# A change to a kernel

A Trainium2 kernel in Tile. Each change is traced through the code before it is run; then its result is given, and at the end why.

## The reference

~~~python
import math
import jax, jax.numpy as jnp
from jax import lax
import numpy as np
D_MODEL = 1024
BATCH = 1
SEQ = 2048
DEPTH = 2
N_MEM = 256
BLOCK_Q = 128
MIX_WIDTH = D_MODEL
MEM_WIDTH = D_MODEL // 4
MAIN_WIDTH = MIX_WIDTH - MEM_WIDTH
MEM_HEADS = 4
MEM_DIM = MEM_WIDTH // MEM_HEADS
MLA_V = 64
MLA_HEADS = MAIN_WIDTH // MLA_V
MLA_NOPE = 64
MLA_ROPE = 32
MLA_QK = MLA_NOPE + MLA_ROPE
Q_LORA = 384
KV_LORA = 256
ROPE_THETA = 10000.0
MAX_POS_OFFSET = 4096
FOX_DIM = 64
FOX_HEADS = MAIN_WIDTH // FOX_DIM
EPS = 1e-6
N_A = (DEPTH + 1) // 2
N_B = DEPTH // 2
A_IN = Q_LORA + KV_LORA + MLA_ROPE + MEM_WIDTH + MIX_WIDTH
B_IN = 3 * MAIN_WIDTH + FOX_HEADS + MEM_WIDTH + MIX_WIDTH
kernel_name = "hybrid_mla_fox_memory_trunk"
def rms_norm(x, g):
    xf = x.astype(jnp.float32)
    y = xf * lax.rsqrt(jnp.mean(xf * xf, axis=-1, keepdims=True) + EPS)
    return (y * g.astype(jnp.float32)).astype(x.dtype)
def split_cols(a, sizes):
    idx = np.cumsum(sizes)[:-1].tolist()
    return jnp.split(a, idx, axis=-1)
def rope(x, pos):
    half = x.shape[-1] // 2
    inv = ROPE_THETA ** (-jnp.arange(half, dtype=jnp.float32) / half)
    ang = pos.astype(jnp.float32)[..., None] * inv
    if x.ndim == 4:
        ang = ang[:, :, None, :]
    cos, sin = jnp.cos(ang), jnp.sin(ang)
    x1 = x[..., :half].astype(jnp.float32)
    x2 = x[..., half:].astype(jnp.float32)
    return jnp.concatenate([x1 * cos - x2 * sin, x2 * cos + x1 * sin], axis=-1).astype(x.dtype)
def causal_block_attention(q, k, v, scale, log_f_cum=None):
    B, S, H, Dk = q.shape
    nb = S // BLOCK_Q
    qb = q.reshape(B, nb, BLOCK_Q, H, Dk).swapaxes(0, 1)
    blk = jnp.arange(nb)
    key_pos = jnp.arange(S)
    if log_f_cum is not None:
        f_t = log_f_cum.transpose(0, 2, 1)
        fb = jnp.moveaxis(f_t.reshape(B, H, nb, BLOCK_Q), 2, 0)
        xs = (blk, qb, fb)
    else:
        xs = (blk, qb)
    def one_block(args):
        i, q_i = args[0], args[1]
        s = jnp.einsum('bqhd,bkhd->bhqk', q_i, k,
                       preferred_element_type=jnp.float32) * scale
        if log_f_cum is not None:
            s = s + (args[2][..., None].astype(jnp.float32) - f_t[:, :, None, :].astype(jnp.float32))
        q_pos = i * BLOCK_Q + jnp.arange(BLOCK_Q)
        mask = key_pos[None, :] <= q_pos[:, None]
        s = jnp.where(mask, s, -jnp.inf)
        p = jax.nn.softmax(s, axis=-1)
        return jnp.einsum('bhqk,bkhd->bqhd', p.astype(v.dtype), v)
    out = lax.map(one_block, xs)
    return out.swapaxes(0, 1).reshape(B, S, H, v.shape[-1])
def memory_attention(q, k, v):
    s = jnp.einsum('bshd,bmhd->bhsm', q, k,
                   preferred_element_type=jnp.float32) * (MEM_DIM ** -0.5)
    p = jax.nn.softmax(s, axis=-1)
    return jnp.einsum('bhsm,bmhd->bshd', p.astype(v.dtype), v)
def mla_mixer(c_q, c_kv, k_r, pos, q_norm, kv_norm, w_q_up, w_kv_up):
    B, S, _ = c_q.shape
    q = (rms_norm(c_q, q_norm) @ w_q_up).reshape(B, S, MLA_HEADS, MLA_QK)
    q_nope, q_rope = q[..., :MLA_NOPE], rope(q[..., MLA_NOPE:], pos)
    kv = (rms_norm(c_kv, kv_norm) @ w_kv_up).reshape(B, S, MLA_HEADS, MLA_NOPE + MLA_V)
    k_nope, v = kv[..., :MLA_NOPE], kv[..., MLA_NOPE:]
    k_rope = jnp.broadcast_to(rope(k_r, pos)[:, :, None, :], (B, S, MLA_HEADS, MLA_ROPE))
    qf = jnp.concatenate([q_nope, q_rope], axis=-1)
    kf = jnp.concatenate([k_nope, k_rope], axis=-1)
    out = causal_block_attention(qf, kf, v, MLA_QK ** -0.5)
    return out.reshape(B, S, MAIN_WIDTH)
def fox_mixer(q, k, v, f_logit, b_f):
    B, S, _ = q.shape
    log_f = jax.nn.log_sigmoid(f_logit.astype(jnp.float32) + b_f.astype(jnp.float32))
    log_f_cum = jnp.cumsum(log_f, axis=1)
    qh = q.reshape(B, S, FOX_HEADS, FOX_DIM)
    kh = k.reshape(B, S, FOX_HEADS, FOX_DIM)
    vh = v.reshape(B, S, FOX_HEADS, FOX_DIM)
    out = causal_block_attention(qh, kh, vh, FOX_DIM ** -0.5, log_f_cum)
    return out.reshape(B, S, MAIN_WIDTH)
def setup_inputs(seed: int = 0) -> dict:
    key = jax.random.key(seed)
    ks = jax.random.split(key, 16)
    f32 = jnp.float32
    def nrm(k, shape, fan_in):
        return jax.random.normal(k, shape, f32) * (fan_in ** -0.5)
    def gain(k, shape):
        return 1.0 + 0.01 * jax.random.normal(k, shape, f32)
    x = jax.random.normal(ks[0], (BATCH, SEQ, D_MODEL), f32)
    mem = jax.random.normal(ks[1], (BATCH, N_MEM, D_MODEL), f32)
    positions = (jax.random.randint(ks[2], (BATCH, 1), 0, MAX_POS_OFFSET, dtype=jnp.int32)
                 + jnp.arange(SEQ, dtype=jnp.int32)[None, :])
    return {
        "x": x,
        "mem": mem,
        "positions": positions,
        "norm_pre": gain(ks[3], (DEPTH, D_MODEL)),
        "norm_post": gain(ks[4], (DEPTH, D_MODEL)),
        "mem_norm": gain(ks[5], (D_MODEL,)),
        "w_mem_kv": nrm(ks[6], (DEPTH, D_MODEL, 2 * MEM_WIDTH), D_MODEL),
        "w_out": nrm(ks[7], (DEPTH, MIX_WIDTH, D_MODEL), MIX_WIDTH),
        "w_in_a": nrm(ks[8], (N_A, D_MODEL, A_IN), D_MODEL),
        "q_norm_a": gain(ks[9], (N_A, Q_LORA)),
        "kv_norm_a": gain(ks[10], (N_A, KV_LORA)),
        "w_q_up_a": nrm(ks[11], (N_A, Q_LORA, MLA_HEADS * MLA_QK), Q_LORA),
        "w_kv_up_a": nrm(ks[12], (N_A, KV_LORA, MLA_HEADS * (MLA_NOPE + MLA_V)), KV_LORA),
        "w_in_b": nrm(ks[13], (N_B, D_MODEL, B_IN), D_MODEL),
        "b_f": jax.random.uniform(ks[14], (N_B, FOX_HEADS), f32, 1.0, 4.0),
    }
def reference(x, mem, positions, norm_pre, norm_post, mem_norm, w_mem_kv, w_out,
              w_in_a, q_norm_a, kv_norm_a, w_q_up_a, w_kv_up_a, w_in_b, b_f):
    B, S, _ = x.shape
    M = mem.shape[1]
    mem_n = rms_norm(mem, mem_norm)
    h = x
    for i in range(DEPTH):
        j = i // 2
        hn = rms_norm(h, norm_pre[i])
        mkv = (mem_n @ w_mem_kv[i]).reshape(M, 2, MEM_HEADS, MEM_DIM) if False else \
            (mem_n @ w_mem_kv[i]).reshape(B, M, 2, MEM_HEADS, MEM_DIM)
        k_m, v_m = mkv[:, :, 0], mkv[:, :, 1]
        if i % 2 == 0:
            proj = hn @ w_in_a[j]
            c_q, c_kv, k_r, q_m, gate = split_cols(
                proj, [Q_LORA, KV_LORA, MLA_ROPE, MEM_WIDTH, MIX_WIDTH])
            main = mla_mixer(c_q, c_kv, k_r, positions, q_norm_a[j], kv_norm_a[j],
                             w_q_up_a[j], w_kv_up_a[j])
        else:
            proj = hn @ w_in_b[j]
            q, k, v, f_logit, q_m, gate = split_cols(
                proj, [MAIN_WIDTH, MAIN_WIDTH, MAIN_WIDTH, FOX_HEADS, MEM_WIDTH, MIX_WIDTH])
            main = fox_mixer(q, k, v, f_logit, b_f[j])
        mem_out = memory_attention(q_m.reshape(B, S, MEM_HEADS, MEM_DIM), k_m, v_m)
        y = jnp.concatenate([main, mem_out.reshape(B, S, MEM_WIDTH)], axis=-1) * jax.nn.silu(gate)
        h = h + rms_norm(y @ w_out[i], norm_post[i])
    return h
_drawn_inputs = setup_inputs
def setup_inputs(seed=0):
    import zlib
    import numpy as np
    out = dict(_drawn_inputs(seed))
    spreads = {}
    factors = {'norm_pre': 3.072,
     'norm_post': 5.169,
     'mem_norm': 6.571,
     'q_norm_a': 7.62,
     'kv_norm_a': 4.515}
    for name, (base, spread) in spreads.items():
        noise = np.random.default_rng([zlib.crc32(name.encode()), seed]).standard_normal(out[name].shape)
        drawn = base * np.exp(spread * noise) if base else spread * noise
        out[name] = __import__('jax').numpy.asarray(drawn.astype(out[name].dtype))
    for name, factor in factors.items():
        out[name] = (out[name] * factor).astype(out[name].dtype)
    return out
~~~

## The kernel

This version passes the check below. Parts that the changes do not touch are left out, as marked.

~~~python
import math
from contextlib import ExitStack
import numpy as np
import concourse.bass as bass
import concourse.bass_isa as bass_isa
import concourse.tile as tile
from concourse import mybir
from concourse._compat import with_exitstack
F32 = mybir.dt.float32
F32R = mybir.dt.float32r
F16 = mybir.dt.float16
BF16 = mybir.dt.bfloat16
I32 = mybir.dt.int32
AF = mybir.ActivationFunctionType
ALU = mybir.AluOpType
AX = mybir.AxisListType
PSUM = bass.MemoryType.PSUM
DRAM = bass.MemoryType.DRAM
P = 128
D = 1024
S = 2048
NT = S // P
KC = D // P
G = 512
NG = S // G
HEADS = 12
DH = 64
NOPE = 64
ROPE = 32
QK = NOPE + ROPE
QL = 384
KVL = 256
NMEM = 256
MEMW = 256
# ... lines 35 to 40 stand in the diff
B_Q, B_K, B_V, B_F, B_QM, B_GATE = 0, 768, 1536, 2304, 2316, 2572
class Trunk:
    def __init__(self, tc, ins, out):
        self.tc, self.nc, self.i, self.out = tc, tc.nc, ins, out
        self.alt = 0
    def hi(self, eng, out, in_, scale=1.0):
        nc = self.nc
        if eng == "act":
            nc.scalar.activation(out, in_, AF.Copy, scale=scale)
        elif eng == "dve":
            if isinstance(scale, float) and scale == 1.0:
                nc.vector.tensor_copy(out, in_)
            else:
                nc.vector.tensor_scalar(out, in_, scale, None, op0=ALU.mult)
        else:
            nc.gpsimd.tensor_scalar(out, in_, scale, 0.0, op0=ALU.mult, op1=ALU.add)
    def lo(self, eng, out, in_, hi, scale=1.0):
        nc = self.nc
        e = nc.vector if eng == "dve" else nc.gpsimd
        if hi.dtype == F32R:
            hi = hi.bitcast(F32)
        if isinstance(scale, float) and scale == 1.0:
            e.tensor_tensor(out=out, in0=in_, in1=hi, op=ALU.subtract)
        else:
            e.scalar_tensor_tensor(out=out, in0=in_, scalar=scale, in1=hi, op0=ALU.mult, op1=ALU.subtract)
    def evac(self, out, in_):
        self.alt ^= 1
        if self.alt:
            self.nc.scalar.activation(out, in_, AF.Copy)
        else:
            self.nc.vector.tensor_copy(out, in_)
    def rstd(self, pool, ssq, n, width, bufs=None):
        nc = self.nc
        v = pool.tile([P, width], F32, name="rs_v", tag="rs_v", bufs=bufs)
        s = pool.tile([P, width], F32, name="rs_s", tag="rs_s", bufs=bufs)
        r = pool.tile([P, width], F32, name="rs_r", tag="rs_r", bufs=bufs)
        t = pool.tile([P, width], F32, name="rs_t", tag="rs_t", bufs=bufs)
        o = pool.tile([P, width], F32, name="rs_o", tag="rs_o", bufs=bufs)
        nc.vector.tensor_scalar(v, ssq, 1.0 / n, EPS, op0=ALU.mult, op1=ALU.add)
        nc.scalar.activation(s, v, AF.Sqrt)
        nc.vector.reciprocal(r, s)
        nc.vector.tensor_tensor(out=t, in0=r, in1=r, op=ALU.mult)
        nc.vector.tensor_tensor(out=t, in0=t, in1=v, op=ALU.mult)
# ... lines 84 to 86 left out
    def mm3(self, out, pairs, start=True, stop=True):
        nc = self.nc
        n = len(pairs)
        for i, (a, b) in enumerate(pairs):
            nc.tensor.matmul(out, lhsT=a, rhs=b, start=start and i == 0, stop=stop and i == n - 1)
    def constants(self, ctx):
        tc, nc, i = self.tc, self.nc, self.i
        cp = ctx.enter_context(tc.tile_pool(name="consts", bufs=1))
# ... lines 95 to 97 left out
        nc.gpsimd.affine_select(out=idf, in_=idf, compare_op=ALU.not_equal, fill=1.0, base=0,
# ... lines 99 to 101 left out
        idb = cp.tile([P, P], BF16, name="idb")
        nc.vector.tensor_copy(idb, idf)
        mqk = cp.tile([P, P], BF16, name="mqk")
        nc.gpsimd.memset(mqk, 0.0)
        nc.gpsimd.affine_select(out=mqk, in_=mqk, compare_op=ALU.is_ge, fill=NEG, base=0,
                                pattern=[[-1, P]], channel_multiplier=1)
        mkq = cp.tile([P, P], BF16, name="mkq")
        nc.gpsimd.memset(mkq, 0.0)
        nc.gpsimd.affine_select(out=mkq, in_=mkq, compare_op=ALU.is_ge, fill=NEG, base=0,
# ... lines 111 to 113 left out
        self.idf, self.idr, self.idb, self.mqk, self.mkq, self.ones = idf, idr, idb, mqk, mkq, ones
        dp = ctx.enter_context(tc.tile_pool(name="scratch", bufs=1, space=DRAM))
# ... lines 116 to 125 left out
        self.fr = dp.tile([HEADS, 1 + 2 * NG, S], F32R, name="frd")
        self.vs = [dp.tile([S, HEADS * DH], F32, name=f"vs{l}") for l in range(2)]
        self.qms = [[dp.tile([P, S], F32, name=f"qms{l}_{c}") for c in range(2)] for l in range(2)]
        self.gs = [[dp.tile([P, S], F32, name=f"gs{l}_{c}") for c in range(KC)] for l in range(2)]
        self.kms = [[dp.tile([P, NMEM], F32, name=f"kms{l}_{c}") for c in range(2)] for l in range(2)]
# ... lines 131 to 134 left out
    def norm_t(self, pools, src, gain, hi_out, lo_out, sizes=D):
        nc = self.nc
        xp, sp, pp = pools
# ... lines 138 to 145 left out
        for half in range(2):
            pt = pp.tile([P, 4, P], F32, name="npt", tag="npt")
            for j in range(4):
                c = half * 4 + j
                nc.tensor.transpose(pt[:, j, :], xn[:, c * P:(c + 1) * P], self.idf)
            h = hi_out[:, half * 4:half * 4 + 4, :]
            self.hi("act", h, pt)
            self.lo("dve", lo_out[:, half * 4:half * 4 + 4, :], pt, h)
    def mem_kv(self):
        tc, nc, i = self.tc, self.nc, self.i
        with tc.tile_pool(name="mk", bufs=1) as mp, tc.tile_pool(name="mkx", bufs=2) as xp, \
             tc.tile_pool(name="mks", bufs=2) as sp, \
             tc.tile_pool(name="mkp", bufs=2, space=PSUM) as pp, \
             tc.tile_pool(name="mkp2", bufs=2, space=PSUM) as p2:
# ... lines 160 to 166 left out
            for l in range(2):
# ... lines 168 to 171 left out
                for c in range(KC):
                    self.hi("pool", wh[:, c, :], w[:, c, :])
                    self.lo("dve", wl[:, c, :], w[:, c, :], wh[:, c, :])
# ... lines 175 to 192 left out
    def rope_tables(self, tp, pp):
# ... lines 194 to 206 left out
        two_pi = 2.0 * math.pi
        parts, rest = [], two_pi
        for bits in (5, 13, 21):
            c = math.floor(rest * 2.0 ** bits) / 2.0 ** bits
            parts.append(c)
            rest -= c
        parts.append(float(np.float32(rest)))
        magic = 1.5 * 2.0 ** 23
        pi = float(np.nextafter(np.float32(math.pi), np.float32(0.0)))
        for g in range(NG):
# ... lines 217 to 222 left out
            for which, dst in (("cos", self.cos), ("sin", self.sin)):
# ... lines 224 to 232 left out
                if which == "cos":
                    nc.vector.tensor_scalar(r, r, math.pi / 2, None, op0=ALU.add)
# ... lines 235 to 238 left out
                else:
                    nc.scalar.activation(o, r, AF.Sin, scale=col[:, 1:2])
                nc.sync.dma_start(out=dst[:, sl], in_=o)
    def chunk_w(self, wp, wsrc, cols, eng_lo="pool"):
        nc = self.nc
        n = sum(b - a for a, b in cols)
        w = wp.tile([P, KC, P], F32, name="cw", tag="cw")
        off = 0
        for a, b in cols:
            nc.sync.dma_start(out=w[:, :, off:off + b - a], in_=wsrc[:, a:b].rearrange("(c p) n -> p c n", p=P))
            off += b - a
# ... lines 250 to 252 left out
        self.lo(eng_lo, wl[:, :, 0:n], w[:, :, 0:n], wh[:, :, 0:n])
        return wh, wl, n
    def proj_chunk(self, wp, stp, pp, wsrc, cols, hn, sink):
        wh, wl, n = self.chunk_w(wp, wsrc, cols)
        st = stp.tile([P, S], F32, name="pst", tag="pst")
        for g in range(NG):
# ... lines 259 to 271 left out
    def prologue(self, hp, src, l):
        tc, nc, i = self.tc, self.nc, self.i
        hn = []
        for g in range(NG):
            hh = hp.tile([P, KC, G], F32R, name=f"hh{g}")
            hl = hp.tile([P, KC, G], F32R, name=f"hl{g}")
            hn.append((hh, hl))
        with tc.tile_pool(name="prx", bufs=2) as xp, tc.tile_pool(name="prs", bufs=3) as sp, \
             tc.tile_pool(name="prp", bufs=3, space=PSUM) as pp, tc.tile_pool(name="prg", bufs=1) as gp:
# ... lines 281 to 287 left out
    def proj_a(self):
        tc, nc, i = self.tc, self.nc, self.i
        w = i["w_in_a"][0]
        with tc.tile_pool(name="hn", bufs=1) as hp:
            hn = self.prologue(hp, lambda t: i["x"][0, t * P:(t + 1) * P, :], 0)
            with tc.tile_pool(name="pw", bufs=2) as wp, tc.tile_pool(name="pst", bufs=2) as stp, \
                 tc.tile_pool(name="rt", bufs=1) as tp, \
                 tc.tile_pool(name="pp", bufs=6, space=PSUM) as pp:
# ... lines 296 to 318 left out
    def up_a(self):
        tc, nc, i = self.tc, self.nc, self.i
        with tc.tile_pool(name="uw", bufs=1) as up, tc.tile_pool(name="uwr", bufs=2) as rp, \
             tc.tile_pool(name="uc", bufs=2) as cpool, tc.tile_pool(name="us", bufs=2) as sp, \
             tc.tile_pool(name="ust", bufs=3) as stp, \
             tc.tile_pool(name="upp", bufs=5, space=PSUM) as pp, tc.tile_pool(name="ups", bufs=1, space=PSUM) as pss, \
             tc.tile_pool(name="upv", bufs=2, space=PSUM) as pv:
# ... lines 326 to 332 left out
            W = {}
            for nm, n, kc in (("qn", 768, 3), ("qr", 384, 3), ("qs", 384, 3), ("kn", 768, 2), ("kv", 768, 2)):
                W[nm] = [(up.tile([P, n], F32R, name=f"w{nm}h{c}"), up.tile([P, n], F32R, name=f"w{nm}l{c}"))
                         for c in range(kc)]
            hr = ROPE // 2
            for c in range(3):
                w = rp.tile([P, HEADS, QK], F32, name="uwq", tag="uw")
                nc.sync.dma_start(out=w.rearrange("p h d -> p (h d)"), in_=i["w_q_up_a"][0, c * P:(c + 1) * P, :])
                for nm, segs, d in (("qn", ((0, NOPE, 0),), NOPE), ("qr", ((NOPE, ROPE, 0),), ROPE),
                                    ("qs", ((NOPE + hr, hr, 0), (NOPE, hr, hr)), ROPE)):
                    h, lo = (x.rearrange("p (h d) -> p h d", d=d) for x in W[nm][c])
                    for a, n, o in segs:
                        self.hi("act", h[:, :, o:o + n], w[:, :, a:a + n])
                        self.lo("dve" if nm != "qs" else "pool", lo[:, :, o:o + n], w[:, :, a:a + n], h[:, :, o:o + n])
            for c in range(2):
                w = rp.tile([P, HEADS, NOPE + DH], F32, name="uwk", tag="uw")
                nc.sync.dma_start(out=w.rearrange("p h d -> p (h d)"), in_=i["w_kv_up_a"][0, c * P:(c + 1) * P, :])
                for nm, a in (("kn", 0), ("kv", NOPE)):
                    h, lo = (x.rearrange("p (h d) -> p h d", d=DH) for x in W[nm][c])
                    self.hi("pool", h, w[:, :, a:a + DH])
                    self.lo("dve", lo, w[:, :, a:a + DH], h)
            for g in range(NG):
# ... lines 355 to 360 left out
                for c in range(5):
                    self.hi("act", ch[:, c, :], c32[:, c, :], scale=gq[:, c:c + 1])
                    self.lo("dve", cl[:, c, :], c32[:, c, :], ch[:, c, :], scale=gq[:, c:c + 1])
                rs = []
                for nm, lo_c, hi_c, n in (("q", 0, 3, QL), ("k", 3, 5, KVL)):
                    acc = sp.tile([P, G], F32, name="uacc" + nm, tag="uacc" + nm, bufs=1)
                    nc.gpsimd.tensor_tensor(out=acc, in0=c32[:, lo_c, :], in1=c32[:, lo_c, :], op=ALU.mult)
                    for c in range(lo_c + 1, hi_c):
                        t = sp.tile([P, G], F32, name="usq", tag="usq")
                        nc.gpsimd.tensor_tensor(out=t, in0=c32[:, c, :], in1=c32[:, c, :], op=ALU.mult)
                        nc.gpsimd.tensor_tensor(out=acc, in0=acc, in1=t, op=ALU.add)
                    ps = pss.tile([P, G], F32, name="uss", tag="uss")
                    nc.tensor.matmul(ps, lhsT=self.ones, rhs=acc, start=True, stop=True)
                    v = self.rstd(sp, ps, n, G, bufs=1)
                    r = sp.tile([P, G], F32, name="ur" + nm, tag="ur" + nm)
                    nc.gpsimd.tensor_scalar(r, v, 1.0, 0.0, op0=ALU.mult, op1=ALU.add)
                    rs.append(r)
# ... lines 378 to 382 left out
                def up_mm(nm, m, lo_c):
                    ps = pp.tile([P, G], F32, name="upp", tag="upp")
                    prs = []
                    for c in range(len(W[nm])):
                        h, lo = W[nm][c]
                        ms = slice(m * P, (m + 1) * P)
                        prs += [(h[:, ms], ch[:, lo_c + c, :]), (h[:, ms], cl[:, lo_c + c, :]), (lo[:, ms], ch[:, lo_c + c, :])]
# ... lines 390 to 396 left out
                for m in range(3):
                    pr = up_mm("qr", m, 0)
# ... lines 399 to 411 left out
                for t in range(4):
# ... lines 413 to 418 left out
                    for n in range(2):
# ... lines 420 to 422 left out
                        for c in range(2):
                            h, lo = W["kv"][c]
                            prs += [(ch[:, 3 + c, tsl], h[:, ns]), (ch[:, 3 + c, tsl], lo[:, ns]), (cl[:, 3 + c, tsl], h[:, ns])]
                        self.mm3(ps, prs)
                        nc.scalar.activation(st[:, ns], ps, AF.Copy, scale=rt)
                    nc.sync.dma_start(out=self.vs[0][g * G + t * P:g * G + (t + 1) * P, :], in_=st)
    def proj_b(self):
# ... lines 430 to 432 left out
        with tc.tile_pool(name="hn", bufs=1) as hp, tc.tile_pool(name="fl", bufs=1) as fp:
            hn = self.prologue(hp, lambda t: self.h1[t], 1)
            fl = fp.tile([P, NT, HEADS], F32, name="flog")
            with tc.tile_pool(name="vw", bufs=2) as wp, tc.tile_pool(name="vst", bufs=3) as stp, \
                 tc.tile_pool(name="vpp", bufs=6, space=PSUM) as pp:
                for ch in range(3):
# ... lines 439 to 443 left out
                    for c in range(KC):
                        self.hi("pool", wh[:, c], wr[:, c])
                        self.lo("pool" if ch else "dve", wl[:, c], wr[:, c], wh[:, c])
# ... lines 447 to 458 left out
            with tc.tile_pool(name="pw", bufs=2) as wp, tc.tile_pool(name="pst", bufs=2) as stp, \
                 tc.tile_pool(name="ft", bufs=1) as tp, tc.tile_pool(name="pp", bufs=5, space=PSUM) as pp, \
                 tc.tile_pool(name="fpp", bufs=2, space=PSUM) as fpp:
# ... lines 462 to 471 left out
    def forget(self, tp, fpp, fl):
# ... lines 473 to 480 left out
        nc.vector.tensor_tensor(out=a, in0=a, in1=z, op=ALU.min)
        e = tp.tile([P, NT, HEADS], F32, name="fe")
        nc.scalar.activation(e, a, AF.Exp)
        nc.scalar.activation(e, e, AF.Ln, bias=1.0)
        nc.vector.tensor_scalar(z, z, 0.0, None, op0=ALU.min)
        lf = tp.tile([P, NT, HEADS], F32, name="flf")
        nc.vector.tensor_tensor(out=lf, in0=z, in1=e, op=ALU.subtract)
        cum = tp.tile([P, NT, HEADS], F32, name="fcum")
        nc.vector.memset(cum[:, 0, :], 0.0)
        for t in range(1, NT):
            nc.vector.tensor_tensor(out=cum[:, t, :], in0=cum[:, t - 1, :], in1=lf[:, t - 1, :], op=ALU.add)
        tri = tp.tile([P, P], F32, name="ftri")
        nc.gpsimd.memset(tri, 1.0)
        nc.gpsimd.affine_select(out=tri, in_=tri, compare_op=ALU.is_ge, fill=0.0, base=0,
                                pattern=[[1, P]], channel_multiplier=-1)
        F = tp.tile([HEADS, S], F32, name="fF")
        for g in range(NG):
            ps = fpp.tile([HEADS, G], F32, name="fps", tag="fps")
            for j in range(4):
                t = g * 4 + j
                o = ps[:, j * P:(j + 1) * P]
                nc.tensor.matmul(o, lhsT=lf[:, t, :], rhs=tri, start=True, stop=False)
                nc.tensor.matmul(o, lhsT=cum[:, t, :], rhs=self.ones, start=False, stop=True)
            nc.vector.tensor_copy(F[:, g * G:(g + 1) * G], ps)
        one = tp.tile([HEADS, G], F32R, name="fone")
        nc.vector.tensor_copy(one, self.ones[0:HEADS, 0:1].to_broadcast([HEADS, G]))
        for b in range(NG):
            sl = slice(b * G, (b + 1) * G)
            nc.gpsimd.dma_start(out=self.fr[:, 0, sl], in_=one)
            for g in range(NG):
                d = tp.tile([HEADS, G], F32, name="fd", tag="fd")
                nc.vector.tensor_scalar(d, F[:, sl], F[:, g * G:g * G + 1], -math.sqrt(DH), op0=ALU.subtract, op1=ALU.mult)
                dh = tp.tile([HEADS, G], F32R, name="fdh", tag="fdh", bufs=2)
                nc.vector.tensor_copy(dh, d)
                dl = tp.tile([HEADS, G], F32R, name="fdl", tag="fdl", bufs=2)
                self.lo("dve", dl, d, dh)
                nc.gpsimd.dma_start(out=self.fr[:, 1 + 2 * g, sl], in_=dh)
                nc.gpsimd.dma_start(out=self.fr[:, 2 + 2 * g, sl], in_=dl)
    def attention(self, l, y):
        tc, nc = self.tc, self.nc
        with ExitStack() as ctx:
            e = ctx.enter_context
            pools = dict(
                kr=e(tc.tile_pool(name="a_kr", bufs=1)), k=e(tc.tile_pool(name="a_k", bufs=2)),
# ... lines 525 to 531 stand in the diff
            self.ap = pools
            if l == 1:
                self.qm_t, self.qb_t = [], []
                ind = pools["c"].tile([1 + 2 * NG, NG, G], F32, name="ind")
                nc.gpsimd.memset(ind, 1.0)
                for g in range(NG):
                    for lo_b, hi_b in ((-(1 + 2 * g), 0), (0, 2 + 2 * g)):
                        cm = 1 if lo_b else -1
                        base = lo_b if lo_b else hi_b
                        nc.gpsimd.affine_select(out=ind[:, g, :], in_=ind[:, g, :], compare_op=ALU.is_ge, fill=0.0,
                                                base=base, pattern=[[0, G]], channel_multiplier=cm)
                for g in range(NG):
                    qm = pools["c"].tile([DH + 1 + 2 * NG, G], F32R, name=f"qm{g}")
                    qb = pools["c"].tile([DH + 1 + 2 * NG, G], F32R, name=f"qb{g}")
                    for t in (qm, qb):
                        nc.vector.tensor_copy(t[DH:DH + 1 + 2 * NG, :], ind[:, g, :])
                    self.qm_t.append(qm)
                    self.qb_t.append(qb)
            units = []
            for h in range(HEADS):
                st = {}
                for g in range(NG):
                    units.append(("mla" if l == 0 else "fox", h, g, st))
            for h in range(MEMH):
                st = {}
# ... lines 557 to 582 stand in the diff
        self.nk = {"mla": 4 * (g + 1), "fox": 4 * (g + 1), "mem": NMEM // P}[kind]
        self.scale = QK ** -0.5 if kind == "mla" else DH ** -0.5
        self.causal = kind != "mem"
    def load(self):
        K, nc, l, h, g, st = self.K, self.K.nc, self.l, self.h, self.g, self.st
        ap = K.ap
        sl = slice(g * G, (g + 1) * G)
        r = slice((h % 2) * DH, (h % 2) * DH + DH)
        if not st:
            self.load_head()
        if self.kind == "mla":
# ... lines 594 to 601 stand in the diff
            self.nmrow = qh[QK:QK + 1]
            self.passes = [((kh, QK + 1), (qh, QK + 1)), ((kl, QK), (qh, QK)), ((kh, QK), (ql, QK))]
            self.mx_ops = ((qh, QK), (kh, QK))
        else:
            src = K.qbs[h // 2] if self.kind == "fox" else K.qms[l][h // 2]
# ... lines 607 to 613 stand in the diff
                qb, qm = K.qb_t[g], K.qm_t[g]
                K.hi("pool", qm[0:DH], q[0:DH])
# ... lines 616 to 622 stand in the diff
            self.nmrow = qb[DH:DH + 1]
            self.passes = [((ka, P), (qa, P)), ((kb, nb), (qb, nb))]
    def load_head(self):
        K, nc, l, h, st = self.K, self.K.nc, self.l, self.h, self.st
        ap = K.ap
        r = slice((h % 2) * DH, (h % 2) * DH + DH)
        n = self.nk_all()
        if self.kind == "mla":
            kr = ap["kr"].tile([QK, S], F32, name="kraw", tag="kraw")
            nc.sync.dma_start(out=kr[0:NOPE], in_=K.ks[h // 2][r, :])
            nc.sync.dma_start(out=kr[NOPE:QK], in_=K.krs)
            kh = ap["k"].tile([QK + 1, S], F32R, name="kh", tag="kh")
            kl = ap["k"].tile([QK, S], F32R, name="kl", tag="kl")
            nc.vector.tensor_copy(kh[QK:QK + 1], K.ones[0:1, 0:1].to_broadcast([1, S]))
            for b in range(NG):
                sl = slice(b * G, (b + 1) * G)
                K.hi("pool", kh[0:QK, sl], kr[:, sl])
                K.lo("pool", kl[:, sl], kr[:, sl], kh[0:QK, sl])
            st["k"] = (kh, kl)
            vsrc = K.vs[l]
        else:
            w = n * P
            src = K.kbs[h // 2] if self.kind == "fox" else K.kms[l][h // 2]
            nb = DH + 1 + (2 * NG if self.kind == "fox" else 0)
            kr = ap["kr"].tile([P, w], F32, name="kraw", tag="kraw")
            nc.sync.dma_start(out=kr[0:DH], in_=src[r, :])
            nc.sync.dma_start(out=kr[DH:P], in_=src[r, :])
            ka = ap["k"].tile([P, w], F32R, name="kh", tag="kh")
            kb = ap["k"].tile([nb, w], F32R, name="kl", tag="kl")
            if self.kind == "fox":
                nc.gpsimd.dma_start(out=kb[DH:nb], in_=K.fr[h])
            else:
                nc.vector.tensor_copy(kb[DH:DH + 1], K.ones[0:1, 0:1].to_broadcast([1, w]))
            for b in range(max(1, w // G)):
                sl = slice(b * G, min((b + 1) * G, w))
                K.hi("pool", ka[:, sl], kr[:, sl])
                K.hi("dve", kb[0:DH, sl], kr[0:DH, sl])
                K.lo("pool", ka[DH:P, sl], kr[DH:P, sl], ka[DH:P, sl])
            st["k"] = (ka, kb)
            vsrc = K.vs[l] if self.kind == "fox" else K.vms[l]
        v = ap["v"].tile([P, n, DH], F32, name="vraw", tag="vraw")
        nc.sync.dma_start(out=v, in_=vsrc[:, h * DH:(h + 1) * DH].rearrange("(t p) d -> p t d", p=P))
        m = ap["s"].tile([P, 1], F32, name="vm", tag="vm")
        nc.vector.tensor_reduce(out=m, in_=v.rearrange("p t d -> p (t d)"), axis=AX.X, op=ALU.max, apply_absolute_value=True)
        ma = ap["s"].tile([P, 1], F32, name="vma", tag="vma")
        nc.gpsimd.partition_all_reduce(ma, m, channels=P, reduce_op=bass_isa.ReduceOp.max)
        nc.vector.tensor_scalar(ma, ma, 1.0e-30, None, op0=ALU.max)
        e = ap["s"].tile([P, 1], F32, name="ve", tag="ve")
        nc.vector.tensor_scalar(e.bitcast(I32), ma.bitcast(I32), 0x7F800000, None, op0=ALU.bitwise_and)
        sc = ap["s"].tile([P, 1], F32, name="vsc", tag="vsc")
        nc.vector.reciprocal(sc, e)
        nc.vector.tensor_scalar(sc, sc, 2.0 ** 14, None, op0=ALU.mult)
        iv = ap["s"].tile([P, 1], F32, name="viv", tag="viv")
        nc.vector.tensor_scalar(iv, e, 2.0 ** -14, None, op0=ALU.mult)
        vh = ap["v"].tile([P, n, DH + 2], F16, name="vh", tag="vh")
        vl = ap["v"].tile([P, n, DH], F16, name="vl", tag="vl")
        nc.gpsimd.memset(vh[:, :, DH:DH + 2], 1.0)
        K.hi("pool", vh[:, :, 0:DH], v, scale=sc)
        K.lo("dve", vl, v, vh[:, :, 0:DH], scale=sc)
        st["v"] = (vh, vl, iv)
    def nk_all(self):
        return NT if self.causal else NMEM // P
# ... lines 685 to 734 stand in the diff
                steps.append([(j, 0, 0, G, False), (j + 1, G, 0, G, False)])
            d = 4 * g
            steps.append([(d, 0, 0, G, True), (d + 1, G, P, G - P, True), (d + 3, 2 * G - P, 3 * P, P, True)])
            steps.append([(d + 2, 0, 2 * P, 2 * P, True)])
        else:
            steps.append([(0, 0, 0, G, False), (1, G, 0, G, False)])
# ... lines 741 to 778 stand in the diff
        vh, vl, _ = self.st["v"]
        if self.pv is None:
            self.pv = K.ap["pv"].tile([P, 4, DH + 1], F32, name="pv", tag="pv")
        for kt, off, q0, w, diag in blocks:
            for t in range(q0 // P, 4):
                o = off + t * P - q0
                for i, (p, v, n) in enumerate(((ph, vh, DH + 1), (ph, vl, DH), (pl, vh, DH + 1))):
                    nc.tensor.matmul(self.pv[:, t, 0:n], lhsT=p[:, o:o + P], rhs=v[:, kt, 0:n],
                                     start=self.first, stop=False, skip_group_check=True)
                    self.first = False
    def finish(self):
        K, nc, g, h = self.K, self.K.nc, self.g, self.h
        ap = K.ap
        iv = self.st["v"][2]
        r = ap["s"].tile([P, 4], F32, name="r4", tag="r4")
        nc.vector.reciprocal(r, self.pv[:, :, DH])
        col = (h if self.causal else HEADS + h) * DH
        nc.vector.scalar_tensor_tensor(out=self.y[:, 4 * g:4 * g + 4, col:col + DH], in0=self.pv[:, :, 0:DH], scalar=iv,
                                       in1=r[:, :, None].to_broadcast([P, 4, DH]), op0=ALU.mult, op1=ALU.mult)
def out_proj(K, l, y, resid, dst):
    tc, nc, i = K.tc, K.nc, K.i
    with tc.tile_pool(name="ow", bufs=1) as wp, tc.tile_pool(name="owr", bufs=2) as rp, \
         tc.tile_pool(name="ox", bufs=2) as xp, tc.tile_pool(name="os", bufs=3) as sp, \
         tc.tile_pool(name="opt", bufs=4, space=PSUM) as pt_, tc.tile_pool(name="opo", bufs=2, space=PSUM) as po:
        gain = wp.tile([P, D], F32, name="ogain")
        K.bcast_row(gain, i["norm_post"][l])
        W = []
        for c in range(KC):
            w = rp.tile([P, D], F32, name="ow", tag="ow")
            nc.sync.dma_start(out=w, in_=i["w_out"][l, c * P:(c + 1) * P, :])
            wh = wp.tile([P, D], F32R, name=f"owh{c}")
            wl = wp.tile([P, D], F32R, name=f"owl{c}")
            K.hi("act" if c % 2 else "dve", wh, w)
            K.lo("pool" if c % 2 else "dve", wl, w, wh)
            W.append((wh, wl))
        for t in range(NT):
            if t % 2 == 0:
                gt = xp.tile([P, KC, 2 * P], F32, name="ogt", tag="ogt")
                for c in range(KC):
                    nc.sync.dma_start(out=gt[:, c, :], in_=K.gs[l][c][:, t * P:(t + 2) * P])
            h = xp.tile([P, D], F32, name="oh", tag="oh")
            nc.sync.dma_start(out=h, in_=resid(t))
            zh = xp.tile([P, KC, P], F32R, name="ozh", tag="ozh")
            zl = xp.tile([P, KC, P], F32R, name="ozl", tag="ozl")
            for half in range(2):
                hs = slice(half * 4, half * 4 + 4)
                pt = pt_.tile([P, 4, P], F32, name="opt", tag="opt")
                for j in range(4):
                    c = half * 4 + j
# ... lines 828 to 831 left out
                K.lo("pool", zl[:, hs, :], z, zh[:, hs, :])
# ... lines 833 to 846 left out
def trunk_kernel(ctx, tc, ins, out):
    K = Trunk(tc, ins, out)
# ... lines 849 to 852 left out
    with tc.tile_pool(name="ya", bufs=1) as yp:
# ... lines 854 to 857 left out
    with tc.tile_pool(name="yb", bufs=1) as yp:
# ... lines 859 to 877 left out
~~~

## The check

Each version is built for the chip and then run in the instruction-level simulator with its race detector on. The run must end, and the outputs must be finite and agree with the reference within bounds. A version can fail by a data race, a semaphore race, a deadlock, NaN or inf, wrong values, a read of memory that it has not written, or a refusal by the build. The simulator fills memory that was never written with NaN and refuses most reads of bytes that still belong to an earlier tile. Tile gives a tile its slot at its first write; tiles of one tag take their slots in the order in which the code first writes them, while other ready work may be reordered; a deadlock over slots is found when the kernel is built.

## Change 1, to the kernel above

~~~diff
--- before.py
+++ after.py
@@ -35,6 +35,8 @@
 MEMH = 4
 EPS = 1e-6
 THETA = 10000.0
+LEAD = 3.0
+LAG = 2
 LOGP = 8.0 * math.log(2.0)
 NEG = -1.0e30
 A_CQ, A_CKV, A_KR, A_QM, A_GATE = 0, 384, 640, 672, 928
@@ -525,7 +527,7 @@
                 q=e(tc.tile_pool(name="a_q", bufs=2)), v=e(tc.tile_pool(name="a_v", bufs=2)),
                 p=e(tc.tile_pool(name="a_p", bufs=3)), s=e(tc.tile_pool(name="a_s", bufs=3)),
                 c=e(tc.tile_pool(name="a_c", bufs=1)),
-                ps=e(tc.tile_pool(name="a_ps", bufs=2, space=PSUM)),
+                ps=e(tc.tile_pool(name="a_ps", bufs=4, space=PSUM)),
                 pm=e(tc.tile_pool(name="a_pm", bufs=2, space=PSUM)),
                 pv=e(tc.tile_pool(name="a_pv", bufs=2, space=PSUM)),
             )
@@ -557,26 +559,50 @@
                 for g in range(NG):
                     units.append(("mem", h, g, st))
             objs = [Unit(self, l, y, *u) for u in units]
-            n = len(objs)
-            objs[0].load()
-            objs[1].load()
-            for _ in objs[0].max_steps():
-                pass
-            objs[0].nm()
-            for u in range(n):
-                if u + 2 < n:
-                    objs[u + 2].load()
-                nxt = list(objs[u + 1].max_closures()) if u + 1 < n else []
-                steps = objs[u].main_closures()
-                k = 0
-                for si, s in enumerate(steps):
-                    want = math.ceil(len(nxt) * (si + 1) / len(steps))
-                    while k < want:
-                        nxt[k]()
-                        k += 1
-                    s()
-                if u + 1 < n:
-                    objs[u + 1].nm()
+            run_units(objs)
+def run_units(objs):
+    n = len(objs)
+    maxq = []
+    for u, o in enumerate(objs):
+        for f, c in o.max_closures():
+            maxq.append((u, f, c))
+        maxq.append((u, o.nm, 0.0))
+    start, t = [], 0.0
+    need = [0.0] * n
+    for u, f, c in maxq:
+        need[u] += c
+    acc, lead = 0.0, 0.0
+    for u, o in enumerate(objs):
+        start.append(t)
+        acc += need[u]
+        lead = max(lead, acc - t)
+        t += sum(c for _, c in o.main_closures())
+    lead += LEAD
+    loaded = 0
+    k = 0
+    done = 0.0
+    pend = []
+    def advance(target):
+        nonlocal k, done, loaded
+        while k < len(maxq) and done <= target:
+            u, f, c = maxq[k]
+            while loaded < min(n, u + 2):
+                objs[loaded].load()
+                loaded += 1
+            f()
+            done += c
+            k += 1
+    def flush(keep):
+        while len(pend) > keep:
+            pend.pop(0)()
+    t = 0.0
+    for u, o in enumerate(objs):
+        for f, c in o.main_closures():
+            advance(t + lead)
+            f(pend)
+            flush(LAG)
+            t += c
+    flush(0)
 class Unit:
     def __init__(self, K, l, y, kind, h, g, st):
         self.K, self.l, self.y, self.kind, self.h, self.g, self.st = K, l, y, kind, h, g, st
@@ -594,8 +620,8 @@
             q = ap["q"].tile([QK, G], F32, name="qraw", tag="qraw")
             nc.sync.dma_start(out=q[0:NOPE], in_=K.qs[h // 2][r, sl])
             nc.sync.dma_start(out=q[NOPE:QK], in_=K.qrs[h // 4][(h % 4) * ROPE:(h % 4 + 1) * ROPE, sl])
-            qh = ap["q"].tile([QK + 1, G], F32R, name="qh", tag="qh", bufs=3)
-            ql = ap["q"].tile([QK, G], F32R, name="ql", tag="ql", bufs=3)
+            qh = ap["q"].tile([QK + 1, G], F32R, name="qh", tag="qh", bufs=5)
+            ql = ap["q"].tile([QK, G], F32R, name="ql", tag="ql", bufs=5)
             K.hi("pool", qh[0:QK], q)
             K.lo("pool", ql, q, qh[0:QK])
             kh, kl = st["k"]
@@ -607,7 +633,7 @@
             q = ap["q"].tile([P, G], F32, name="qraw", tag="qraw")
             nc.sync.dma_start(out=q[0:DH], in_=src[r, sl])
             nc.sync.dma_start(out=q[DH:P], in_=src[r, sl])
-            qa = ap["q"].tile([P, G], F32R, name="qh", tag="qh", bufs=3)
+            qa = ap["q"].tile([P, G], F32R, name="qh", tag="qh", bufs=5)
             K.hi("pool", qa, q)
             ka, kb = st["k"]
             if self.kind == "fox":
@@ -616,7 +642,7 @@
                 nb = DH + 1 + 2 * NG
                 self.mx_ops = ((qm, nb), (kb, nb))
             else:
-                qb = ap["q"].tile([DH + 1, G], F32R, name="ql", tag="ql", bufs=3)
+                qb = ap["q"].tile([DH + 1, G], F32R, name="ql", tag="ql", bufs=5)
                 nb = DH + 1
                 self.mx_ops = ((qa, DH), (kb, DH))
             K.lo("pool", qb[0:DH], q[0:DH], qa[0:DH])
@@ -685,50 +711,42 @@
     def max_closures(self):
         K, nc, g = self.K, self.K.nc, self.g
         ap = K.ap
-        (q, qr), (k, kr) = self.mx_ops
-        self.mx = ap["s"].tile([P, 4, 2], F32, name="mx", tag="mx")
-        nchunk = (self.nk * P + 2 * G - 1) // (2 * G)
-        self.nchunk = nchunk
         out = []
         for t in range(4):
             nk = (4 * g + t + 1 if self.causal else self.nk) * P
-            def f(t=t, nk=nk):
-                for c in range((nk + 2 * G - 1) // (2 * G)):
-                    w = min(2 * G, nk - c * 2 * G)
-                    ps = ap["pm"].tile([P, 2 * G], F32, name="pm", tag="pm", bufs=1)
-                    for a in range(0, w, G):
-                        b = min(a + G, w)
-                        k0 = c * 2 * G + a
-                        diag = self.causal and k0 + b - a == nk
-                        nc.tensor.matmul(ps[:, a:b], lhsT=q[0:qr, t * P:(t + 1) * P], rhs=k[0:kr, k0:k0 + b - a],
-                                         start=True, stop=not diag)
-                        if diag:
-                            nc.tensor.matmul(ps[:, b - P:b], lhsT=K.idb, rhs=K.mqk, start=False, stop=True)
+            for c in range((nk + G - 1) // G):
+                def f(t=t, nk=nk, c=c):
+                    (q, qr), (k, kr) = self.mx_ops
+                    if t == 0 and c == 0:
+                        self.mx = ap["s"].tile([P, 4, NG], F32, name="mx", tag="mx", bufs=4)
+                        if self.causal and g:
+                            nc.gpsimd.memset(self.mx, -3.0e38)
+                    w = min(G, nk - c * G)
+                    diag = self.causal and c * G + w == nk
+                    ps = ap["pm"].tile([P, G], F32, name="pm", tag="pm")
+                    nc.tensor.matmul(ps[:, 0:w], lhsT=q[0:qr, t * P:(t + 1) * P], rhs=k[0:kr, c * G:c * G + w],
+                                     start=True, stop=not diag)
+                    if diag:
+                        nc.tensor.matmul(ps[:, w - P:w], lhsT=K.idb, rhs=K.mqk, start=False, stop=True)
                     nc.vector.tensor_reduce(out=self.mx[:, t, c:c + 1], in_=ps[:, 0:w], axis=AX.X, op=ALU.max)
-                if nchunk == 2 and nk <= 2 * G:
-                    nc.vector.tensor_copy(self.mx[:, t, 1:2], self.mx[:, t, 0:1])
-            out.append(f)
+                out.append((f, 0.065 + 0.00104 * min(G, nk - c * G)))
+        self.nchunk = g + 1 if self.causal else 1
         return out
-    def max_steps(self):
-        for f in self.max_closures():
-            yield f()
     def nm(self):
         K, nc = self.K, self.K.nc
         ap = K.ap
         nm = ap["s"].tile([P, 4], F32R, name="nm", tag="nm")
         m = self.mx[:, :, 0]
-        if self.nchunk == 2:
-            m2 = ap["s"].tile([P, 4], F32, name="mx2", tag="mx2")
-            nc.vector.tensor_tensor(out=m2, in0=m, in1=self.mx[:, :, 1], op=ALU.max)
-            m = m2
+        if self.nchunk > 1:
+            m = ap["s"].tile([P, 4], F32, name="mx2", tag="mx2")
+            nc.vector.tensor_reduce(out=m, in_=self.mx[:, :, 0:self.nchunk], axis=AX.X, op=ALU.max)
         nc.vector.tensor_scalar(nm, m, -1.0, LOGP / self.scale, op0=ALU.mult, op1=ALU.add)
-        ps = ap["pm"].tile([1, G], F32, name="pn", tag="pm", bufs=1)
+        ps = ap["pm"].tile([1, G], F32, name="pn", tag="pm")
         for t in range(4):
             nc.tensor.matmul(ps[:, t * P:(t + 1) * P], lhsT=nm[:, t:t + 1], rhs=K.idr, start=True, stop=True)
         nc.scalar.activation(self.nmrow, ps, AF.Copy)
     def main_closures(self):
         g = self.g
-        tiles = []
         steps = []
         if self.causal:
             for j in range(0, 4 * g, 2):
@@ -741,38 +759,40 @@
         self.pv = None
         self.first = True
         out = []
-        pend = []
-        def flush(keep):
-            while len(pend) > keep:
-                self.pv_step(*pend.pop(0))
-        for s in steps:
-            def f(s=s):
-                pend.append(self.s_step(s))
-                flush(1)
-            out.append(f)
-        def fin():
-            flush(0)
-            self.finish()
-        out.append(fin)
+        for j, s in enumerate(steps):
+            def f(pend, s=s, last=j == len(steps) - 1):
+                r = self.s_step(s)
+                def after():
+                    self.pv_step(*r)
+                    if last:
+                        self.finish()
+                pend.append(after)
+            out.append((f, 0.065 + 0.00104 * sum(b[3] for b in s)))
         return out
     def s_step(self, blocks):
         K, nc = self.K, self.K.nc
         ap = K.ap
-        ps = ap["ps"].tile([P, 2 * G], F32, name="ps", tag="ps")
-        for kt, off, q0, w, diag in blocks:
-            n = len(self.passes)
-            for i, ((k, kr), (q, qr)) in enumerate(self.passes):
-                nc.tensor.matmul(ps[:, off:off + w], lhsT=k[0:kr, kt * P:(kt + 1) * P], rhs=q[0:qr, q0:q0 + w],
-                                 start=i == 0, stop=i == n - 1 and not diag)
-            if diag:
-                nc.tensor.matmul(ps[:, off:off + P], lhsT=K.idb, rhs=K.mkq, start=False, stop=True)
+        pf = ap["p"].tile([P, 2 * G], F32, name="pf", tag="pf")
+        ph = ap["p"].tile([P, 2 * G], F16, name="ph", tag="ph", bufs=4)
+        pl = ap["p"].tile([P, 2 * G], F16, name="pl", tag="pl", bufs=4)
         w = max(b[1] + b[3] for b in blocks)
-        pf = ap["p"].tile([P, 2 * G], F32, name="pf", tag="pf")
-        nc.scalar.activation(pf[:, 0:w], ps[:, 0:w], AF.Exp, scale=self.scale)
-        ph = ap["p"].tile([P, 2 * G], F16, name="ph", tag="ph")
-        pl = ap["p"].tile([P, 2 * G], F16, name="pl", tag="pl")
+        for half in range(0, w, G):
+            ps = ap["ps"].tile([P, G], F32, name="ps", tag="ps")
+            for kt, off, q0, bw, diag in blocks:
+                if not half <= off < half + G:
+                    continue
+                o = off - half
+                n = len(self.passes)
+                for i, ((k, kr), (q, qr)) in enumerate(self.passes):
+                    nc.tensor.matmul(ps[:, o:o + bw], lhsT=k[0:kr, kt * P:(kt + 1) * P], rhs=q[0:qr, q0:q0 + bw],
+                                     start=i == 0, stop=i == n - 1 and not diag)
+                if diag:
+                    nc.tensor.matmul(ps[:, o:o + P], lhsT=K.idb, rhs=K.mkq, start=False, stop=True)
+            hw = min(G, w - half)
+            nc.scalar.activation(pf[:, half:half + hw], ps[:, 0:hw], AF.Exp, scale=self.scale)
         K.hi("act", ph[:, 0:w], pf[:, 0:w])
-        K.lo("dve", pl[:, 0:w], pf[:, 0:w], ph[:, 0:w])
+        K.cnt = getattr(K, "cnt", 0) + 1
+        K.lo("pool" if K.cnt % 4 == 0 else "dve", pl[:, 0:w], pf[:, 0:w], ph[:, 0:w])
         return blocks, ph, pl
     def pv_step(self, blocks, ph, pl):
         K, nc, g = self.K, self.K.nc, self.g
~~~

### Trace

1. The hunks, in order.
   - Constants: `LEAD = 3.0` and `LAG = 2` are added.
   - Pool `a_ps`: `bufs` goes from 2 to 4.
   - `attention`: the loop "load two ahead, max one ahead" becomes `run_units`, a cost-driven lead of the max work over the main work.
   - `load`: tags `qh` and `ql` go from 3 to 5 slots (mla, fox and mem forms).
   - `max_closures`: one `[P, G]` PSUM tile per chunk, `mx` becomes `[P, 4, NG]` with 4 slots, a GpSimd memset is added, and `mx_ops` is read late.
   - `nm`: a reduce over `nchunk` columns; `pn` uses the pool's default of 2 slots.
   - `main_closures`, `s_step`: PSUM tiles are per half, `ph`/`pl` have 4 slots, PV steps sit in a shared `pend`, and some `lo` calls move to GpSimd.

2. PSUM. Before: `ps` 2 x 4 KiB is 4 banks, `pm` 1 x 4 KiB is 2 banks, `pv` 2 x 1040 bytes padded is 2 banks. After: 4 + 2 + 2 = 8 banks. It fits, and each matmul output of at most 512 fp32 stays in one bank.

3. SBUF. Growth is 4 x 2 KiB (`qh`, `ql`) plus 2 x 2 KiB (`ph`, `pl`), about 12 KiB. The pools visible in attention come to: kraw 8192, kh/kl 32768, q 24576, v 16512, p 28672, c 24576, about 135300 bytes. `y` is allocated in left-out lines; at `[P, 16, 1024]` F32 it would add 65536, giving about 201 KB, against roughly 212992 usable. Constants and small statistics add a few KB. No overflow is visible.

4. `s_step`. The step `(d,0,0,G)`, `(d+1,G,P,G-P)`, `(d+3,2G-P,3P,P)` has offsets 0, 512 and 896. Half 0 takes block d at o = 0. Half 512 takes o = 0 with width 384 and o = 384 with width 128. All 512 columns are written before the Exp reads `ps[:, 0:hw]`. Could the second block's `start` harm the first? The Trainium skill's PSUM page says `first_mm` clears bits, not data, and the first group, its mask matmul included, is already complete. This closes. The last step has w = 256 and `hw` = 256.

5. Max chunks. For g = 3, t = 0: nk = 1664, chunks are 512, 512, 512, 128, so c reaches 3 = g. For every t, ceil((4g+t+1)/4) = g+1, so all columns `0:nchunk` are written. `mx` is `[P,4,4]`, so c stays in bounds. Mem units have nk = 256 and one chunk. GpSimd writes SBUF only; the new GpSimd `lo` reads `pf` and `ph` in SBUF. All are legal.

6. How far does the max work run ahead? Per causal head:
   - main costs: g0 0.13 + 1.3312 = 1.461; g1 3.721; g2 5.981; g3 8.241; sum 19.40.
   - max costs: g0 1.591; g1 3.981; g2 6.371; g3 8.761; sum 20.70.
   At u = 47, `acc` = 12 x 20.70 = 248.45 and t = 232.85 - 8.24 = 224.61, so the difference is 23.84. Mem units (max 1.325, main 1.13) give about 19.9 at most. `lead` is therefore 23.84 + 3 = 26.84.

7. First trip, `advance(26.84)` before any main step. The max work consumes head 0 (20.70), unit 4 (22.30), unit 5 (26.28) and starts unit 6. At u = 6, `while loaded < min(n, u + 2)` has loaded units 0 to 7. Thus `load`, max and `nm` of units 4 and 5, and `load` of 6 and 7, all precede the main closure of unit 0.

8. Does that deadlock on `qh` with 5 slots? Unit 5's first write of `qh` needs unit 0's slot, freed by main(0), which the code writes later. Main(0) uses tags `ps`, `pf`, `ph`, `pl`, `pv` and `r4`, none of which the load or max work takes. Other ready work may be reordered, so main(0) can be issued while load(5) is held. For mla, main(0) needs only `nm(0)`. `kh` has 2 slots and head 2's load waits for main(3), which needs nothing of head 2. No cycle appears.

9. The fox units do not take `qb` from a rotating tag: `qb, qm = K.qb_t[g], K.qm_t[g]`. These are four fixed tiles per name, reused every four units. The old loop loaded at most u+2 before main u, so the reuse distance of 4 was safe. Is the new distance below 4? By step 7 it is 7.

10. Follow g = 0 in layer 1. load(0) does `K.lo("pool", qb[0:DH], q[0:DH], qa[0:DH])` into `qb_t[0]`, and `nm(0)` writes `self.nmrow = qb[DH:DH + 1]`. Then load(4) (head 1, g 0) writes the same `qb_t[0][0:DH]`, and `nm(4)` overwrites row 64. Only then does main(0) read it through `self.passes = [((ka, P), (qa, P)), ((kb, nb), (qb, nb))]`. Tile orders accesses as the code writes them, so there is no race: main(0) reads head 1's low part and head 1's row maxima. Main(1) likewise reads unit 5's `qb_t[1]`.

11. Does this shared tile create the cycle that step 8 did not find? Main(0) now needs `nm(4)`, whose `qh` is the fifth slot and free. Main(1) needs load(5), freed by main(0); main(2) needs load(6), freed by main(1). A cycle needs load(u+8) before main(u). In main(3), the max position reaches `done` of about 46 (unit 9), so loads reach 10, a distance of 7. Later heads lose 1.3 of lead each. No cycle.

12. `qm_t` is read only by the max closures. load(4) comes once u = 3 begins, after max(0) finished. It is safe.

13. What does the wrong row do? A common shift would cancel in the softmax, but `nmrow` sets the peak of exp at 2^8 through `LOGP`, and `ph` is F16, with a top near 2^16. Another head's maximum leaves room for only 8 ln 2 = 5.5 in scaled score. With `norm_pre` scaled by 3.072, q and k entries have a spread near 3.07, so q·k/8 spreads by about 9.4. Query 0 of the sequence has a single key, so its maxima in two heads differ by about 13 typically; over thousands of rows, excess above 5.5 is practically certain. Then `ph` becomes inf, `pl = pf - ph` is -inf, and `self.pv` adds inf and -inf, giving NaN. In the other direction rows lose fp16 precision or vanish.

14. Remaining: `pend` with `LAG` 2 holds up to three `ph`/`pl` pairs against 4 slots, and two `pv` tiles cover a unit boundary. `finish` runs after the last PV step of its unit. Layer 0 keeps `nmrow` inside each unit's own `qh` or `ql` slot, so it stays correct.

15. Ranking. The overwritten `qb_t[g]` is certain on every schedule, since program order itself puts load(4) and nm(4) before main(0). It should surface in layer 1 as fp16 overflow and NaN. If the F16 conversion clamped instead, the outcome would be wrong values. A slot deadlock from the long lead is a smaller possibility, as no cycle was found. Forecast: NaN or inf in layer 1.

Verdict before the run: it produces NaN or inf (chance of passing: 4 in 100).

### Result

The version produced NaN or inf.

~~~text
NonfiniteError: the PE array's copy of I-24378's weights has 203 nonfinite elements, 1.239013671875%
~~~

## Trying a fix

Steps 9, 10 and 13 hold: the four fixed `qb_t` tiles are overwritten before main reads them. The message's 203 of 128 x 128 weights is 1.239013671875%, which fits `ph` or `pl` as `lhsT`. Each fox unit needs its own `qb`, indicator rows included; the five-slot tag `ql` supplies it.

~~~diff
--- before.py
+++ after.py
@@ -534,6 +534,7 @@
             self.ap = pools
             if l == 1:
-                self.qm_t, self.qb_t = [], []
+                self.qm_t = []
                 ind = pools["c"].tile([1 + 2 * NG, NG, G], F32, name="ind")
+                self.ind = ind
                 nc.gpsimd.memset(ind, 1.0)
                 for g in range(NG):
@@ -545,9 +546,6 @@
                 for g in range(NG):
                     qm = pools["c"].tile([DH + 1 + 2 * NG, G], F32R, name=f"qm{g}")
-                    qb = pools["c"].tile([DH + 1 + 2 * NG, G], F32R, name=f"qb{g}")
-                    for t in (qm, qb):
-                        nc.vector.tensor_copy(t[DH:DH + 1 + 2 * NG, :], ind[:, g, :])
+                    nc.vector.tensor_copy(qm[DH:DH + 1 + 2 * NG, :], ind[:, g, :])
                     self.qm_t.append(qm)
-                    self.qb_t.append(qb)
             units = []
             for h in range(HEADS):
@@ -638,5 +636,7 @@
             ka, kb = st["k"]
             if self.kind == "fox":
-                qb, qm = K.qb_t[g], K.qm_t[g]
+                qm = K.qm_t[g]
+                qb = ap["q"].tile([DH + 1 + 2 * NG, G], F32R, name="ql", tag="ql", bufs=5)
+                nc.vector.tensor_copy(qb[DH:DH + 1 + 2 * NG, :], K.ind[:, g, :])
                 K.hi("pool", qm[0:DH], q[0:DH])
                 nb = DH + 1 + 2 * NG
~~~

Every fox unit now keeps its own low part and maximum row until its main work, even when loads are written seven units ahead. Space falls by 8 KiB, since `ql` already has five slots for the mem units. The new risk is a slot cycle: unit 5's `nm` now waits for main(0) while holding a `pm` slot. Main(0) needs only unit 0's results, and layer 0 has the same pattern, so no cycle appears. Chance of passing: 88 in 100.

The patched version passed the check.

The run confirms that a `qb` per fox unit removes the nonfinite values and builds without a slot deadlock; the patched version was not run on a chip. The patch cures the fault. It adds one vector copy per fox unit, and unit 5's row write in `nm` now waits until main(0) has used its `qb`. Its low part had to wait for main(0) before the patch as well, since `lo` reads `qa`, whose tag `qh` has five slots. "layer 0 has the same pattern" is false: there the max work reads `qh` itself, so it waits before taking a `pm` slot.

## Why change 1 failed

The rule comes from the code: program order decides the contents of a tile that is written again, and Tile keeps that order, so nothing is unordered and no race is reported. Before the change, the old loop's lead of two units protected the four `qb_t` tiles, whose reuse distance is four. A chip would compute the same wrong rows; how its F16 conversion treats the overflow is not run.

The trace in hindsight. The forecast was right, by the real cause. Steps 9 and 10 decided it, on the counts of steps 6 and 7, which hold when recounted. Step 3 took the size of `y` from left-out lines, and step 13 estimated the score spread from the input factors. The result settles two doubts: the build found no slot deadlock, and the overflow shows as nonfinite weights, not as a clamp. The patched version keeps `lead` as it was, so the longer lead was harmful only through the reused `qb_t` tiles.

To carry over. When a change lets loads or precomputation run further ahead, compare the new distance in units, from a tile's write to its last read, with the reuse distance of every hand-rotated tile list such as `qb_t`, because Tile orders those accesses as written and reports no race.
